# A change to a kernel

A Trainium2 kernel in Tile. Each change is traced through the code before it is run; then its result is given, and at the end why.

## The inputs

From the reference program:

~~~python
D_MODEL = 1024
BATCH = 1
SEQ = 256
DEPTH = 2
D_MIX = D_MODEL
HEAD_DIM = 64
A_HEADS = 6
A_DIM = A_HEADS * HEAD_DIM
IDX_HEADS = 4
IDX_DIM = 64
TOPK_MAX = 256
Q_BLOCK = 128
B_HEADS = 6
B_DK = 64
B_DV = 64
B_DIM = B_HEADS * B_DV
HGRN_CHUNK = 64
C_GROUPS = 4
C_DIM = D_MIX - A_DIM - B_DIM
C_GROUP_DIM = C_DIM // C_GROUPS
C_CHUNK = 128
ROPE_THETA = 10000.0
F_DENSE = 2816
N_EXPERTS = 8
TOP_K = 2
F_EXPERT = 3584
N_DENSE = (DEPTH + 1) // 2
N_MOE = DEPTH // 2
EPS = 1e-6
IN_WIDTHS = (A_DIM, HEAD_DIM, HEAD_DIM, IDX_HEADS * IDX_DIM, IDX_DIM, IDX_HEADS, B_HEADS * B_DK, B_HEADS * B_DK, B_HEADS * B_DV, B_HEADS * B_DV, 2 * C_DIM)
IN_DIM = sum(IN_WIDTHS)
kernel_name = "hybrid_dsa_hgrn2_gmlp_moe_block"
_drawn_inputs = setup_inputs
def setup_inputs(seed: int = 0) -> dict:
    key = jax.random.key(seed)
    ks = jax.random.split(key, 24)
    nrm = lambda k, shape, s: jax.random.normal(k, shape, jnp.float32) * s
    x = nrm(ks[0], (BATCH, SEQ, D_MODEL), 1.0)
    c = nrm(ks[1], (BATCH, D_MODEL), 1.0)
    offsets = jax.random.randint(ks[2], (BATCH, 1), 0, 4096, dtype=jnp.int32)
    positions = offsets + jnp.arange(SEQ, dtype=jnp.int32)[None, :]
    return {
        "x": x,
        "c": c,
        "positions": positions,
        "w_ada": nrm(ks[3], (DEPTH, D_MODEL, 6 * D_MODEL), 0.5 * D_MODEL ** -0.5),
        "b_ada": nrm(ks[4], (DEPTH, 6 * D_MODEL), 0.02),
        "g_norm_mix": 1.0 + nrm(ks[5], (DEPTH, D_MODEL), 0.02),
        "g_norm_ffn": 1.0 + nrm(ks[6], (DEPTH, D_MODEL), 0.02),
        "w_in": nrm(ks[7], (DEPTH, D_MODEL, IN_DIM), D_MODEL ** -0.5),
        "w_out": nrm(ks[8], (DEPTH, D_MIX, D_MODEL), D_MIX ** -0.5),
        "hgrn_lb_logits": nrm(ks[9], (DEPTH, B_HEADS * B_DK), 0.5),
        "hgrn_out_norm": 1.0 + nrm(ks[10], (DEPTH, B_DV), 0.02),
        "gmlp_vnorm_g": 1.0 + nrm(ks[11], (DEPTH, C_DIM), 0.02),
        "gmlp_vnorm_b": nrm(ks[12], (DEPTH, C_DIM), 0.02),
        "gmlp_w_s": nrm(ks[13], (DEPTH, C_GROUPS, C_CHUNK, C_CHUNK), C_CHUNK ** -0.5),
        "gmlp_b_s": 1.0 + nrm(ks[14], (DEPTH, C_GROUPS, C_CHUNK), 0.02),
        "ffn_w_gate": nrm(ks[15], (N_DENSE, D_MODEL, F_DENSE), D_MODEL ** -0.5),
        "ffn_w_up": nrm(ks[16], (N_DENSE, D_MODEL, F_DENSE), D_MODEL ** -0.5),
        "ffn_w_down": nrm(ks[17], (N_DENSE, F_DENSE, D_MODEL), F_DENSE ** -0.5),
        "moe_w_router": nrm(ks[18], (N_MOE, D_MODEL, N_EXPERTS), D_MODEL ** -0.5),
        "moe_w_gate": nrm(ks[19], (N_MOE, N_EXPERTS, D_MODEL, F_EXPERT), D_MODEL ** -0.5),
        "moe_w_up": nrm(ks[20], (N_MOE, N_EXPERTS, D_MODEL, F_EXPERT), D_MODEL ** -0.5),
        "moe_w_down": nrm(ks[21], (N_MOE, N_EXPERTS, F_EXPERT, D_MODEL), F_EXPERT ** -0.5),
        "g_final": 1.0 + nrm(ks[22], (D_MODEL,), 0.02),
    }
def setup_inputs(seed=0):
    import zlib
    import numpy as np
    out = dict(_drawn_inputs(seed))
    spreads = {}
    factors = {'g_norm_mix': 3.318,
     'g_norm_ffn': 3.084,
     'hgrn_out_norm': 7.275,
     'gmlp_vnorm_g': 8.0,
     'gmlp_vnorm_b': 23.982,
     'gmlp_b_s': 8.0,
     'g_final': 8.046}
    for name, (base, spread) in spreads.items():
        noise = np.random.default_rng([zlib.crc32(name.encode()), seed]).standard_normal(out[name].shape)
        drawn = base * np.exp(spread * noise) if base else spread * noise
        out[name] = __import__('jax').numpy.asarray(drawn.astype(out[name].dtype))
    for name, factor in factors.items():
        out[name] = (out[name] * factor).astype(out[name].dtype)
    return out
~~~

## The kernel

This version passes the check below. Parts that the changes do not touch are left out, as marked.

~~~python
import math
from contextlib import ExitStack
import concourse.bass as bass
import concourse.tile as tile
from concourse import mybir
from concourse._compat import with_exitstack
F32 = mybir.dt.float32
F32R = mybir.dt.float32r
BF16 = mybir.dt.bfloat16
I32 = mybir.dt.int32
U32 = mybir.dt.uint32
AF = mybir.ActivationFunctionType
OP = mybir.AluOpType
AX = mybir.AxisListType
PSUM = bass.MemoryType.PSUM
P = 128
S = 256
D = 1024
KC = D // P
NL = 2
F_DENSE = 2816
F_EXP = 3584
NE = 8
# ... lines 24 to 29 left out
GROUPS = "bf bg bq iq tb aq cu cv".split()
C_ID, C_TRI, C_ONE, C_IOTA = (P * i for i in range(4))
C_MEAN = 4 * P
C_I8 = C_MEAN + 1
C_HALF = C_I8 + NE
C_FRQ = C_HALF + 1
C_SGN = C_FRQ + 1
C_W = C_SGN + 1
F_SW32, F_SW64, F_INV, F_TRIL = (P * i for i in range(4))
F_RST = 4 * P
F_BLK = F_RST + S
F_W = F_BLK + 2
NEG = -1.0e30
ORDER = ["bf bg bq iq ada ada tb ada aq cu cv ada", "bf iq bq tb aq cu bg cv"]
# ... lines 44 to 51 stand in the diff
TWO_PI_A = 6.28125
TWO_PI_B = 0.0019350051879882812
TWO_PI_C = 2.0 * math.pi - TWO_PI_A - TWO_PI_B
@with_exitstack
def trunk(ctx: ExitStack, tc: tile.TileContext, I, out):
    nc = tc.nc
    V, A, G, T = nc.vector, nc.scalar, nc.gpsimd, nc.tensor
    base = ctx.enter_context(tc.tile_pool(name="base", bufs=1))
# ... lines 60 to 67 stand in the diff
    ps = ctx.enter_context(tc.tile_pool(name="ps", bufs=1, space=PSUM))
    def ph(name, w=512):
        return ps.tile([P, 512], F32, tag="ph", name=name, bufs=2)[:, :w]
    def pt(name, w=512):
        return ps.tile([P, 512], F32, tag="pt", name=name, bufs=2)[:, :w]
    def pb(name, w=512):
        return ps.tile([P, 512], F32, tag="pb", name=name, bufs=3)[:, :w]
    def pc(name, w=512):
        return ps.tile([P, 512], F32, tag="pc", name=name, bufs=1)[:, :w]
    late1 = hold.tile([P, 4096], F32, tag="late1", name="late1")
    late2 = hold.tile([P, 4096], F32, tag="late2", name="late2")
    def three(t, i, n=3):
        return t[:, i * S:(i + n) * S].rearrange("p (a s) -> p a s", a=n)
    qz_ = late1[:, :6 * S].rearrange("p (a e s) -> p a e s", a=3, e=2)
    hx_ = [three(late1, 6), three(late1, 9)]
    hb_ = three(late1, 12)
    cos_ = late1[:, 15 * S:]
    R_ = three(late2, 0, 6)
    lg_ = three(late2, 6, 6)
    vb_ = late2[:, 12 * S:15 * S].rearrange("p (t c) -> p t c", t=2)
    kB_ = late2[:, 15 * S:]
    def load_raw(src, name, cuts=1):
        n = 1
        for s in src.shape[1:]:
            n *= s
        t = rawp.tile([P, 4096], F32, tag="raw", name=name)
        v = t[:, :n]
        if len(src.shape) == 3:
            src = src.rearrange("p k n -> p (k n)")
        n //= cuts
        for i in range(cuts):
            nc.sync.dma_start(v[:, i * n:(i + 1) * n], src[:, i * n:(i + 1) * n])
        return v
    def late(ins):
        tc.keep_in_program_order(ins)
    def split(v, name, pin=False):
        n = v.shape[1]
        hi = wp.tile([P, 1024], F32R, tag="whi", name="h_" + name)[:, :n]
        lo = wp.tile([P, 1024], F32R, tag="wlo", name="l_" + name)[:, :n]
        A.copy(hi, v)
        x = V.tensor_tensor(lo, v, hi.bitcast(F32), op=OP.subtract)
        if pin:
            late(x)
        return hi, lo
    def mm3(o, a, b, first, last):
        T.matmul(o, a[0], b[0], start=first, stop=False)
        T.matmul(o, a[1], b[0], start=False, stop=False)
        T.matmul(o, a[0], b[1], start=False, stop=last)
    condb = fbase.tile([P, D], F32, name="condb")
    nc.sync.dma_start(condb, I["c"].to_broadcast([P, D]))
    bada = fbase.tile([P, NL, 48], F32, name="bada")
    A.dma_start(bada, I["b_ada"])
    gn = base.tile([P, 2 * NL + 1, KC], F32, name="gn")
    A.dma_start(gn, I["gn"])
    cst = base.tile([P, C_W], F32, name="cst")
    G.dma_start(cst, I["cst"])
    csf = fbase.tile([P, F_W], F32, name="csf")
    xT = base.tile([P, KC, S], F32, name="xT")
    A.dma_start(xT, I["xT"])
    posi = fp.tile([P, S], I32, tag="rz", name="posi", bufs=2)
    G.dma_start(posi, I["pos"].to_broadcast([P, S]))
    lbl = fbase.tile([P, NL, 3], F32, name="lbl")
    G.dma_start(lbl, I["lbl"])
    lmask = fbase.tile([P, len(FINE), 64], I32, name="lmask")
    gv = fbase.tile([P, NL, 2, 2], F32, name="gv")
    onorm = fbase.tile([P, NL], F32, name="onorm")
    wr = fbase.tile([P, KC, NE], F32, name="wr")
# ... lines 135 to 143 stand in the diff
    A.activation(condb, condb, AF.Silu)
    mods = [[(base if l else fbase).tile([P, KC], F32, name=f"mod{l}_{i}") for i in range(6)] for l in range(NL)]
    def ada(l, j):
        w = load_raw(I["w_ada"][l, j], f"ada{l}_{j}", 4 if l == 0 and j < 4 else 1)
        i, c = j // 2, 4 * (j % 2)
        m = mods[l][i]
        for q in range(4):
            sc = w[:, q * D:(q + 1) * D]
            V.tensor_tensor_reduce(sc, sc, condb, scale=1.0, scalar=0.0,
                                   op0=OP.mult, op1=OP.add, accum_out=m[:, c + q:c + q + 1])
        V.tensor_tensor(m[:, c:c + 4], m[:, c:c + 4], bada[:, l, 4 * j:4 * j + 4], op=OP.add)
    def ada_steps(l, j):
        w = load_raw(I["w_ada"][l, j], f"ada{l}_{j}")
# ... lines 157 to 159 left out
        for q in range(4):
            sc = w[:, q * D:(q + 1) * D]
            x = V.tensor_tensor_reduce(sc, sc, condb, scale=1.0, scalar=0.0,
                                       op0=OP.mult, op1=OP.add, accum_out=m[:, c + q:c + q + 1])
            late(x)
            if q < 3:
                yield
        V.tensor_tensor(m[:, c:c + 4], m[:, c:c + 4], bada[:, l, 4 * j:4 * j + 4], op=OP.add)
    def mod(l, i):
        return mods[l][i]
    class Norm:
        def __init__(self, name, bank=pc, tmp=None, direct=False):
            self.name, self.n, self.bank, self.route, self.direct = name, 0, bank, None, direct
            self.tmp = tmp or (lambda k: sml.tile([P, S], F32, tag="sq", name=f"sq{name}{k}", bufs=2))
        def mean(self, v, first, last):
            for t in range(2):
                T.matmul(self.acc[:, t:t + 1], v[:, t * P:(t + 1) * P], cst[:, C_MEAN:C_MEAN + 1],
                         start=first and t == 0, stop=last, skip_group_check=True)
        def square(self, k):
            first, last = self.n == 0, self.n == KC - 1
            if first:
                self.acc = self.bank("ms" + self.name)
            if first and not self.direct:
                s_ = self.sum = sml.tile([P, S], F32, tag="sqs", name="sqs" + self.name, bufs=1)
            else:
                s_ = self.tmp(k)
            A.activation(s_, xT[:, k], AF.Square)
            if self.direct:
                self.mean(s_, first, last)
            elif not first:
                V.tensor_tensor(self.sum, self.sum, s_, op=OP.add)
            if self.route is not None:
                for t in range(2):
                    T.matmul(self.acc[:, 8 + 8 * t:16 + 8 * t], xT[:, k, t * P:(t + 1) * P], self.route[:, k],
                             start=first and t == 0, stop=last, skip_group_check=True)
            if last and not self.direct:
                self.mean(self.sum, self.route is None, True)
            self.n += 1
        def rsqrt(self):
            return rsqrt(self.acc[:, 0:2], 2, self.name)
        def factor(self):
            y = self.rsqrt()
            rb = pb("rb" + self.name, S)
            for t in range(2):
                T.matmul(rb[:, t * P:(t + 1) * P], y[:, t:t + 1].to_broadcast([P, P]), ident, start=True, stop=True)
            return rb
    def norm_mod(norm, gain, sc, sh, name):
        rb = norm.factor()
        tc.no_sync_barrier()
        am = sml.tile([P, KC], F32, tag="am", name="am" + name)
        V.scalar_tensor_tensor(am, sc, 1.0, gain, op0=OP.add, op1=OP.mult)
        both = hold.tile([P, 2, KC, S], F32R, tag="hold", name="h" + name)
        hi, lo = both[:, 0], both[:, 1]
# ... lines 213 to 222 left out
        ang = sml.tile([P, S], F32, tag="sq", name="ang", bufs=2)
        n = sml.tile([P, S], F32, tag="sq", name="angn", bufs=2)
# ... lines 225 to 227 left out
        V.tensor_scalar(n, n, MAGIC, None, op0=OP.subtract)
# ... lines 229 to 233 left out
        A.activation(ct, ang, AF.Sin, scale=0.5)
        V.tensor_tensor(ct, ct, ct, op=OP.mult)
# ... lines 236 to 256 left out
    chosen, gated = set(), set()
    def tick(n=1):
        for _ in range(n):
# ... lines 260 to 267 left out
    early = {}
    def first_piece(w, ncol, name):
        early[name] = split(w[:, :D // ncol * ncol], f"{name}0")
    def pieces(w, ncol, name):
        kk = D // ncol
        for k in range(KC):
            if k % kk == 0:
                if k:
                    tick()
                piece = early.pop(name, None) or split(w[:, k * ncol:min(k + kk, KC) * ncol], f"{name}{k}")
            yield tuple(x[:, (k % kk) * ncol:(k % kk + 1) * ncol] for x in piece)
        tick()
    def proj_feat(w, h, ncol, name, put, late=False):
        bk = [pb(f"{name}p{c}") for c in range((ncol + S - 1) // S)]
        os = [bk[c // 2][:, (c % 2) * S:(c % 2) * S + S] for c in range(ncol // P)]
        rounds = (((0, 0), (1, 0)), ((0, 1),)) if late else (((0, 0), (1, 0), (0, 1)),)
        wks = pieces(w, ncol, name)
        for n, ij in enumerate(rounds):
# ... lines 286 to 290 left out
            for k, wk in enumerate(wks):
                for c, o in enumerate(os):
                    x, y = tuple(x[:, c * P:(c + 1) * P] for x in wk), (h[0][:, k], h[1][:, k])
                    for i, j in ij:
                        T.matmul(o, x[i], y[j], start=k + i + j + c % 2 == 0, stop=k == KC - 1 and j == 1,
                                 skip_group_check=True)
        for c, o in enumerate(os):
            put(c, o)
    def proj_tok(w, h, ncol, name, put):
        os = [pb(f"{name}p{t}", ncol) for t in range(2)]
# ... lines 301 to 327 left out
        for g2 in range(2):
# ... lines 329 to 340 left out
    def hgrn(l, qz, kkT, lf, at, vtok, sg, done):
# ... lines 342 to 357 left out
        V.tensor_tensor(bk, b, bk, op=OP.subtract)
# ... lines 359 to 422 left out
        for hp in range(3):
            o = bk[hp // 2][:, (hp % 2) * S:(hp % 2) * S + S]
            for e in range(2):
                rows = slice(64 * e, 64 * e + 64)
# ... lines 427 to 431 left out
            sq = sml.tile([P, S], F32, tag="sq", name=f"hsq{l}_{hp}", bufs=2)
# ... lines 433 to 438 left out
            rb = ph(f"hr{l}_{hp}", S)
# ... lines 440 to 446 left out
    def topk(l, R, kB, iws, bias):
        scores = {}
        for t in (1, 0):
# ... lines 450 to 452 left out
            for e in range(2):
                o = pt(f"ix{l}_{t}{e}").rearrange("p (a s) -> p a s", a=2)[:, :, :n]
                rows = slice(64 * e, 64 * e + 64)
# ... lines 456 to 459 left out
            sc = bias[t][:, :n]
# ... lines 461 to 475 left out
        def close(t):
            sc = scores[t]
# ... lines 478 to 488 left out
    def attend(l, t, R, kB, vtok, bias, oa):
# ... lines 490 to 499 left out
        sm = sml.tile([P, 6], F32, tag="sm", name=f"sm{l}_{t}")
        for e in range(2):
            hs = slice(3 * e, 3 * e + 3)
            rows = slice(64 * e, 64 * e + 64)
# ... lines 504 to 526 left out
        for e in range(2):
            rows = slice(64 * e, 64 * e + 64)
# ... lines 529 to 542 left out
    def mixers(l, h, adas, norm, nxt):
# ... lines 544 to 558 left out
        sg = fp.tile([P, 3, S], F32, tag="sg", name=f"sg{l}")
# ... lines 560 to 562 left out
        at = fp.tile([P, 2, 6, P], F32, tag="at", name=f"at{l}")
# ... lines 564 to 568 left out
        bias = [fp.tile([P, S], F32, tag="score", name=f"sc{l}_{t}", bufs=2) for t in range(2)]
# ... lines 570 to 596 left out
        def put_q(c, o):
            for e in range(2):
                rows = slice(64 * e, 64 * e + 64)
# ... lines 600 to 636 left out
        rest = [(j, ada_steps(l, j)) for j in adas]
# ... lines 638 to 642 left out
        def parts(ks, src, tags):
# ... lines 644 to 683 left out
    def accumulate(l, acc, mix, w, k):
# ... lines 685 to 689 left out
        for m in range(KC):
            o = acc[m % 4][:, (m // 4) * S:(m // 4) * S + S]
            sl = slice(m * P, m * P + P)
# ... lines 693 to 695 left out
    def add_gated(k, o, gate):
        V.scalar_tensor_tensor(xT[:, k], o, gate[:, k:k + 1], xT[:, k], op0=OP.mult, op1=OP.add)
# ... lines 698 to 702 left out
    def dense_ffn(h, gate, adas, norm, nxt):
        acc = [(ph, ph, pt, pt)[i](f"fa{i}") for i in range(4)]
        nf = F_DENSE // P
        def up(f):
# ... lines 707 to 728 left out
            ah = fp.tile([P, S], F32R, tag="score", name=f"fah{f}", bufs=2)
            al = sml.tile([P, S], F32R, tag="sq", name=f"fal{f}", bufs=2)
# ... lines 731 to 733 left out
        def down(f, w, ah, al):
            dn = split(w[:, 2 * D:3 * D], f"f{f}_2")
            for m in range(KC):
                o = acc[m % 4][:, (m // 4) * S:(m // 4) * S + S]
                sl = slice(m * P, m * P + P)
                first = f == 0 and m < 4
                T.matmul(o, dn[0][:, sl], ah, start=first, stop=False, skip_group_check=True)
                T.matmul(o, dn[1][:, sl], ah, start=False, stop=False, skip_group_check=True)
                T.matmul(o, dn[0][:, sl], al, start=False, stop=f == nf - 1, skip_group_check=True)
        prev = None
        na = len(adas)
        for f in range(nf):
# ... lines 746 to 748 left out
            prev = cur
# ... lines 750 to 752 left out
        down(nf - 1, *prev)
        for m in range(KC):
            add_gated(m, acc[m % 4][:, (m // 4) * S:(m // 4) * S + S], gate)
            norm.square(m)
    rt = {}
    def to_tokens(k):
        f, q = divmod(k, 4)
# ... lines 760 to 762 left out
        if q == 0:
            for t in range(2):
                rt["tok"][f, t] = ((ph, pt), (pt, pb))[f][t](f"ht{t}{f}")
        v = rt["v"][k // 6][:, k % 6]
        A.activation(v, xT[:, k], AF.Copy, scale=rt["am"][:, k:k + 1])
        for t in range(2):
            T.transpose(rt["tok"][f, t][:, q * P:(q + 1) * P], v[:, t * P:(t + 1) * P], ident)
    def warm(n, v):
        for _ in range(n):
            late(T.matmul(rt["idle"], ident, v, start=True, stop=True))
    def first_moe(norm):
        am = rt["am"] = base.tile([P, KC], F32, name="amr")
        V.scalar_tensor_tensor(am, mod(1, 4), 1.0, gn[:, 3], op0=OP.add, op1=OP.mult)
        o = pt("rsh", NE)
        v = fbase.tile([P, KC, NE], F32, name="rshk")
        V.tensor_tensor(v, wr, mod(1, 3).unsqueeze(2).to_broadcast([P, KC, NE]), op=OP.mult)
        u = fbase.tile([P, NE], F32, name="rshs")
        V.tensor_reduce(u, v.rearrange("p k e -> p e k"), axis=AX.X, op=OP.add)
        T.matmul(o, ones, u, start=True, stop=True)
        sh = rt["shift"] = base.tile([P, NE], F32, name="rshift")
        V.tensor_copy(sh, o)
# ... lines 784 to 805 stand in the diff
            for i in range(cuts):
                nc.sync.dma_start(t[:, i * n:(i + 1) * n], src[:, i * n:(i + 1) * n])
            return t
        weights = {}
        last = [(NE - 1, NB - 1, n) for n in "gud"] + [(NE - 1, NB - 2, "d")]
        def block(e, fb, n):
            if (e, fb, n) in weights:
                return weights.pop((e, fb, n))
# ... lines 814 to 822 stand in the diff
        lgs = mp.tile([P, 2, NE], F32, name="lgs")
        for t in range(2):
# ... lines 825 to 834 stand in the diff
        m8 = mp.tile([P, 2, 8], F32, name="rm8")
        ix = mp.tile([P, 2, 8], U32, name="rix")
        ixf = mp.tile([P, 2, 2], F32, name="rixf")
        wt = mp.tile([P, 2, 2], F32, name="rwt")
        oh = mp.tile([P, 2, NE], F32, name="roh")
        both = mp.tile([P, 2, NE], F32, name="rboth")
        i8 = cst[:, C_I8:C_I8 + NE]
        for t in range(2):
            V.max(m8[:, t], lgs[:, t])
            V.max_index(ix[:, t], m8[:, t], lgs[:, t])
        V.tensor_copy(ixf, ix[:, :, 0:2])
        i8b = i8.unsqueeze(1).to_broadcast([P, 2, NE])
        V.tensor_tensor(mask, i8b, ixf[:, :, 0:1].to_broadcast([P, 2, NE]), op=OP.is_equal)
        V.tensor_tensor(oh, i8b, ixf[:, :, 1:2].to_broadcast([P, 2, NE]), op=OP.is_equal)
        V.tensor_tensor(both, mask, oh, op=OP.add)
        pos = pc("pos", 2 * NE).rearrange("p (t e) -> p t e", t=2)
        tri = cst[:, C_TRI:C_TRI + P]
        T.matmul(pos[:, 0], tri, both[:, 0], start=True, stop=True)
        T.matmul(pos[:, 1], tri, both[:, 1], start=True, stop=False)
# ... lines 854 to 871 stand in the diff
        most = mp.tile([P, 1], F32, name="most")
        mosti = mp.tile([P, 1], I32, name="mosti")
        def gates():
            V.tensor_scalar(wt[:, :, 0], wt[:, :, 1], 1.0, None, op0=OP.add)
            V.reciprocal(wt[:, :, 0], wt[:, :, 0])
            V.tensor_tensor(wt[:, :, 1], wt[:, :, 1], wt[:, :, 0], op=OP.mult)
            for t in range(2):
                V.tensor_scalar(gate[:, t], mask[:, t], wt[:, t, 0:1], None, op0=OP.mult)
                V.scalar_tensor_tensor(gate[:, t], oh[:, t], wt[:, t, 1:2], gate[:, t], op0=OP.mult, op1=OP.add)
            n = pb("counts", NE)
            T.matmul(n, ones, both[:, 0], start=True, stop=False)
# ... lines 883 to 982 stand in the diff
        todo = []
        prev = None
# ... lines 985 to 1068 stand in the diff
    for k in range(KC):
        norm.square(k)
    for j in range(4):
        ada(0, j)
    for i, n in enumerate(ORDER[0].split()[:2]):
        g = GROUPS.index(n)
        win[0, g] = load_raw(I[f"w_in{g}"][0], f"win0_{g}", 4 if i == 0 else 1)
    for t, n in ((csf, "csf"), (lmask, "lmask"), (gv, "gv"), (onorm, "onorm"), (wr, "wr")):
        nc.sync.dma_start(t, I[n])
    for l in range(NL):
        h = norm_mod(norm, gn[:, l], mod(l, 1), mod(l, 0), f"m{l}")
        norm = Norm(f"f{l}", ph)
        mixers(l, h, list(range(4, 10)) if l == 0 else list(range(ADA1, 12)), norm,
               (lambda: [w_ffn(f) for f in range(2)]) if l == 0 else ahead_moe)
        if l == 0:
            h = norm_mod(norm, gn[:, 2 + l], mod(l, 4), mod(l, 3), f"f{l}")
            norm = Norm("m1", direct=True)
            dense_ffn(h, mod(l, 5), [(0, 10), (0, 11)] + [(1, j) for j in range(ADA1)], norm, lambda: ahead(1))
    front.close()
    moe(norm)
def constants():
# ... lines 1090 to 1094 left out
    c[:, C_MEAN] = 1.0 / D
# ... lines 1096 to 1098 left out
    c[:, C_I8:C_I8 + NE] = np.arange(NE)
# ... lines 1100 to 1112 left out
        same = i[:, None] // (2 * w) == t[None] // (2 * w)
        m[:, li] = same & (i[:, None] % (2 * w) < w)
    return c, f, m
def layout(x, c, positions, w_ada, b_ada, g_norm_mix, g_norm_ffn, w_in, w_out, hgrn_lb_logits, hgrn_out_norm,
# ... lines 1117 to 1122 left out
    a["xT"] = ac(x[0].T.reshape(KC, P, S).transpose(1, 0, 2))
    a["c"] = ac(c)
    a["pos"] = ac(positions.reshape(1, S))
    a["w_ada"] = ac(w_ada.reshape(NL, D, 12, 4, P).transpose(0, 2, 4, 3, 1).reshape(NL, 12, P, 4 * D))
    a["b_ada"] = ac(b_ada.reshape(NL, 48, P).transpose(2, 0, 1))
    g = np.concatenate([g_norm_mix, g_norm_ffn, g_final[None]])
    a["gn"] = ac(g.reshape(2 * NL + 1, KC, P).transpose(2, 0, 1))
    a["lbl"] = ac(hgrn_lb_logits.reshape(NL, 3, P).transpose(2, 0, 1))
# ... lines 1131 to 1134 left out
    for i, gr in enumerate(groups):
        w = np.concatenate(gr, 2)
        a[f"w_in{i}"] = ac(w.reshape(NL, KC, P, -1).transpose(0, 2, 1, 3))
    w = w_out.reshape(NL, KC, P, D)[:, [3, 4, 5, 6, 7, 0, 1, 2]]
    a["w_out"] = ac(w.reshape(NL, 2, 4, P, D).transpose(0, 1, 3, 2, 4).reshape(NL, 2, P, 4096))
    a["gv"] = ac(np.stack([gmlp_vnorm_g, gmlp_vnorm_b], 1).reshape(NL, 2, 2, P).transpose(3, 0, 1, 2))
    a["gbs"] = ac(gmlp_b_s.reshape(NL, 4, 1, P))
    a["gw"] = ac(gmlp_w_s.transpose(0, 3, 1, 2))
    nf = F_DENSE // P
    fg, fu = (w[0].reshape(KC, P, nf, P).transpose(2, 1, 0, 3).reshape(nf, P, D) for w in (ffn_w_gate, ffn_w_up))
    a["ffn"] = ac(np.concatenate([fg, fu, ffn_w_down[0].reshape(nf, P, D)], 2))
    a["wr"] = ac(moe_w_router[0].reshape(KC, P, NE).transpose(1, 0, 2))
    nb = F_EXP // 512
    for n, w in (("mg", moe_w_gate), ("mu", moe_w_up)):
        a[n] = ac(w[0].reshape(NE, KC, P, nb, 512).transpose(0, 3, 2, 1, 4))
    a["md"] = ac(moe_w_down[0].reshape(NE, nb, 4, P, D).transpose(0, 1, 3, 2, 4))
    return a
def kernel(**inputs):
    import numpy as _np
    import concourse.bacc as _bacc
# ... lines 1155 to 1166 stand in the diff
~~~

## The check

Each version is built for the chip and then run in the instruction-level simulator with its race detector on. The run must end, and the outputs must be finite and agree with the reference within bounds. A version can fail by a data race, a semaphore race, a deadlock, NaN or inf, wrong values, a read of memory that it has not written, or a refusal by the build. The simulator fills memory that was never written with NaN and refuses most reads of bytes that still belong to an earlier tile. Tile gives a tile its slot at its first write; tiles of one tag take their slots in the order in which the code first writes them, while other ready work may be reordered; a deadlock over slots is found when the kernel is built. The race detector takes semaphore waits and drains, with what follows from them, as order. Queue order serves between TensorE's matmuls and transposes, except in the row-tile case below; on another engine it does not order a compute instruction's write after an earlier compute instruction's read, whatever the distance. It also counts as data races, when nothing orders them, two engines on one PSUM bank and 32-partition quadrant, reads included; two matmuls from different row tiles of one tiling mode into one bank and quadrant; and two Pool instructions in which different Q7 cores both read or both write the same 16 partitions, the cores being counted from each operand's start partition. A wait on an engine's compute instruction covers its earlier compute instructions. Most reads of SBUF or PSUM bytes last written under another tensor's name are refused, padding included.

## Change 1, to the kernel above

~~~diff
--- before.py
+++ after.py
@@ -44,8 +44,8 @@
 AHEAD = 3
 ADA1 = 11
 PRIORITY = {"hgrn": 60}
-SPARE = (7, 15)
-CYCLE = "raw hold late1 raw raw late2 raw".split()
+CYCLE = "raw hold late1 raw raw late2 raw sp0 sp1 sp2".split()
+CAP = 96
 NEXT = 4
 SENT = -3.0e38
 MAGIC = 12582912.0
@@ -60,8 +60,8 @@
     rawp = ctx.enter_context(tc.tile_pool(name="rawp", bufs=4))
     hold = ctx.enter_context(tc.tile_pool(name="hold", bufs=1))
     tiny = ctx.enter_context(tc.tile_pool(name="tiny", bufs=2))
-    wp = ctx.enter_context(tc.tile_pool(name="wp", bufs=4))
     front = ctx.enter_context(ExitStack())
+    wp = front.enter_context(tc.tile_pool(name="wp", bufs=4))
     fbase = front.enter_context(tc.tile_pool(name="fbase", bufs=1))
     fp = front.enter_context(tc.tile_pool(name="fp", bufs=1))
     sml = front.enter_context(tc.tile_pool(name="sml", bufs=2))
@@ -135,9 +135,9 @@
     ident = cst[:, C_ID:C_ID + P]
     ones = cst[:, C_ONE:C_ONE + P]
     iota = cst[:, C_IOTA:C_IOTA + P]
-    def rsqrt(x, n, name):
-        a = tiny.tile([P, n], F32, tag=f"rs_a{n}", name="rsa" + name)
-        y = tiny.tile([P, n], F32, tag=f"rs_y{n}", name="rsy" + name)
+    def rsqrt(x, n, name, pool=tiny):
+        a = pool.tile([P, n], F32, tag=f"rs_a{n}", name="rsa" + name)
+        y = pool.tile([P, n], F32, tag=f"rs_y{n}", name="rsy" + name)
         V.tensor_scalar(a, x, EPS, None, op0=OP.add)
         G.tensor_tensor(y, a, cst[:, C_HALF:C_HALF + 1].to_broadcast([P, n]), op=OP.pow)
         return y
@@ -784,22 +784,17 @@
         norm.route = sml.tile([P, KC, NE], F32, name="rw", bufs=1)
         V.tensor_tensor(norm.route, wr, am.unsqueeze(2).to_broadcast([P, KC, NE]), op=OP.mult)
     def ahead_moe():
-        w = load_raw(I["mg"][0, 0], "mg0_0")
-        early["w"] = w
-        early["g0_0_0"] = split(w[:, :1024], "g0_0_0")
+        early["w"] = load_raw(I["mg"][0, 0], "mg0_0")
     def moe(norm):
         NB = F_EXP // 512
         mst = ctx.enter_context(ExitStack())
         mp = mst.enter_context(tc.tile_pool(name="mp", bufs=1, reuse_waits="tile"))
         loads = []
         def load(src, name, cuts=1):
-            n = len(loads)
+            tag = CYCLE[len(loads) % len(CYCLE)]
             loads.append(name)
-            if n in SPARE:
-                t = mp.tile([P, 4096], F32, tag="spare", name=name)
-            else:
-                tag = CYCLE[(n - sum(x < n for x in SPARE)) % len(CYCLE)]
-                t = (rawp if tag == "raw" else hold).tile([P, 4096], F32, tag=tag, name=name)
+            pool = rawp if tag == "raw" else mp if tag[:2] == "sp" else hold
+            t = pool.tile([P, 4096], F32, tag=tag, name=name)
             if len(src.shape) == 3:
                 src = src.rearrange("p k n -> p (k n)")
             n = 4096 // cuts
@@ -814,9 +809,8 @@
             return load(I["m" + n][e, fb], f"m{n}{e}_{fb}", 4 if (e, fb, n) in last else 1)
         weights[0, 0, "g"] = early.pop("w")
         loads.append("mg0_0")
-        for x in "u0 g1 u1 d0 g2 u2 d1".split():
+        for x in "u0 g1 u1 d0 g2 u2 d1 g3 u3".split():
             weights[0, int(x[1]), x[0]] = block(0, int(x[1]), x[0])
-        perm = {}
         rt["idle"] = pb("idle", P)
         warm(WARM, norm.sum[:, :P])
         y = norm.rsqrt()
@@ -825,10 +819,10 @@
             V.scalar_tensor_tensor(lgs[:, t], norm.acc[:, 8 + 8 * t:16 + 8 * t], y[:, t:t + 1], rt["shift"],
                                    op0=OP.mult, op1=OP.add)
         tc.no_sync_barrier()
-        def select(e, first, name):
-            s = mp.tile([P, 2, P], F32R, tag="sel", name="sel" + name)
+        def select(at, e, n, name):
+            s = mp.tile([P, 2, P], F32, tag="sel", name="sel" + name, bufs=2)[:, :, :n]
             for t in range(2):
-                V.tensor_scalar(s[:, t], iota, float(first), posm[:, t, e:e + 1], op0=OP.add, op1=OP.is_equal)
+                V.tensor_scalar(s[:, t], iota[:, :n], at[:, t, e:e + 1], None, op0=OP.is_equal)
             return s
         mask = mp.tile([P, 2, NE], F32, name="mask")
         gate = mp.tile([P, 2, NE], F32, name="gate")
@@ -854,18 +848,17 @@
         T.matmul(pos[:, 1], ones, both[:, 0], start=False, stop=True)
         posm = mp.tile([P, 2, NE], F32, name="posm")
         V.tensor_scalar(posm, both, -4096.0, 4096.0, op0=OP.mult, op1=OP.add)
-        hth = mp.tile([P, 2, D], F32R, name="hth")
-        htl = mp.tile([P, 2, D], F32R, name="htl")
+        ht = mp.tile([P, 2, D], F32, name="ht")
         for f in range(2):
             for t in range(2):
                 o, sl = rt["tok"][f, t], slice(512 * f, 512 * f + 512)
-                A.activation(hth[:, t, sl], o, AF.Copy, scale=y[:, t:t + 1])
-                x = V.scalar_tensor_tensor(htl[:, t, sl], o, y[:, t:t + 1], hth[:, t, sl].bitcast(F32),
-                                           op0=OP.mult, op1=OP.subtract)
-                late(x)
+                if f == 0 or t == 0:
+                    A.activation(ht[:, t, sl], o, AF.Copy, scale=y[:, t:t + 1])
+                else:
+                    V.tensor_scalar(ht[:, t, sl], o, y[:, t:t + 1], None, op0=OP.mult)
             if f == 0:
                 V.tensor_tensor(posm, posm, pos[:, 0:2], op=OP.add)
-                first = select(0, 0, "e0")
+                first = select(posm, 0, CAP, "e0")
         V.tensor_tensor(wt[:, :, 1], m8[:, :, 1], m8[:, :, 0], op=OP.subtract)
         A.activation(wt[:, :, 1], wt[:, :, 1], AF.Exp)
         A.preload_act_table_set("silu_and_others")
@@ -883,100 +876,151 @@
             T.matmul(n, ones, both[:, 1], start=False, stop=True)
             V.tensor_reduce(most, n, axis=AX.X, op=OP.max)
             V.tensor_copy(mosti, most)
+        g5m = mp.tile([P, 512], F32, name="g5m")
+        g5x = mp.tile([P, S], F32, name="g5x")
+        grow = mp.tile([P, D], F32, name="grow")
+        xtok = mp.tile([P, 2, D], F32, name="xtok")
+        def rows(o, col, n, w):
+            k = 0
+            for j in range(n):
+                ps_ = slice(j * P // n, (j + 1) * P // n)
+                for i in range(w // P):
+                    T.matmul(o[ps_, i * P:(i + 1) * P], col[:, k:k + 1].to_broadcast([P, P // n]), ident,
+                             start=True, stop=True, skip_group_check=True)
+                    k += 1
+        def row_steps():
+            def gated():
+                o = pc("g5")
+                rows(o, mod(1, 5), 2, 512)
+                A.copy(g5m, o)
+                o = pb("g5x", S)
+                rows(o, mod(1, 5), 4, S)
+                V.tensor_copy(g5x, o)
+            def final(f):
+                o = pc(f"gf{f}")
+                rows(o, gn[:, 4, 4 * f:4 * f + 4], 1, 512)
+                A.copy(grow[:, f * 512:f * 512 + 512], o)
+            def tokens(t):
+                for f in range(2):
+                    o = (pc, pb)[f](f"xt{t}{f}")
+                    for q in range(4):
+                        T.transpose(o[:, q * P:(q + 1) * P], xT[:, 4 * f + q, t * P:(t + 1) * P], ident)
+                    (A.copy, V.tensor_copy)[f](xtok[:, t, f * 512:f * 512 + 512], o)
+            return [gated, lambda: tokens(0), lambda: tokens(1), lambda: final(0), lambda: final(1)]
         def gather4(s, f, name, bank=pc):
-            o = bank(f"ga{name}_{f}")
+            n = s.shape[2]
+            o = bank(f"ga{name}_{f}", 4 * n)
             for q in range(4):
-                k, n = 4 * f + q, 0
+                k = 4 * f + q
                 for t in range(2):
-                    for part in (hth, htl):
-                        T.matmul(o[:, q * P:(q + 1) * P], part[:, t, k * P:(k + 1) * P], s[:, t],
-                                 start=n == 0, stop=n == 3)
-                        n += 1
+                    T.matmul(o[:, q * n:(q + 1) * n], ht[:, t, k * P:(k + 1) * P], s[:, t], start=t == 0, stop=t == 1)
             return o.rearrange("p (k s) -> p k s", k=4)
-        def slot_gate(s, e, name):
-            o = pc("sg" + name, 1)
+        def gated_sel(at, e, n, first, name):
+            s = mp.tile([P, 2, P], F32, tag="selg", name="selg" + name, bufs=2)
+            r = P // n
+            i = iota[:, first:first + n]
+            if r > 1:
+                i = i.unsqueeze(1).to_broadcast([P, r, n])
             for t in range(2):
-                T.matmul(o, s[:, t].bitcast(F32), gate[:, t, e:e + 1], start=t == 0, stop=t == 1)
-            g = mp.tile([P, 1], F32, tag="sgate" + name[0], name="sgs" + name, bufs=4)
-            V.tensor_copy(g, o)
+                v = s[:, t].rearrange("p (r n) -> p r n", r=r) if r > 1 else s[:, t]
+                V.tensor_scalar(v, i, at[:, t, e:e + 1], gate[:, t, e:e + 1], op0=OP.is_equal, op1=OP.mult)
+            return s
+        def scatter_mat(ss, name):
+            o = pc("sm" + name, len(ss) * S)
+            for i, s in enumerate(ss):
+                for t in range(2):
+                    T.transpose(o[:, i * S + t * P:i * S + (t + 1) * P], s[:, t], ident)
+            g = mp.tile([P, 2, S], F32, tag="scat", name="scat" + name)[:, :len(ss)]
+            A.copy(g.rearrange("p a s -> p (a s)"), o)
             return g
-        def scatter_mat(s, name):
-            o = pc("sm" + name, S)
-            for t in range(2):
-                T.transpose(o[:, t * P:(t + 1) * P], s[:, t].bitcast(F32), ident)
-            g = (mp.tile([P, S], F32R, tag="scat", name="scat" + name) if name[0] == "e" else
-                 mp.tile([P, 512], F32R, tag="atl", name="scat" + name, bufs=2)[:, :S])
-            A.copy(g, o)
-            return g
-        def scatter2(y, g, f, name, bank=pc, norm=None):
-            o = bank(f"sc{name}_{f}")
-            for i in range(2):
-                m = 2 * f + i
-                for n in range(2):
-                    T.matmul(o[:, i * S:(i + 1) * S], y[:, n, m * P:(m + 1) * P], g, start=n == 0, stop=n == 1)
-            for i in range(2):
-                add_gated(2 * f + i, o[:, i * S:(i + 1) * S], mod(1, 5))
-                if norm:
-                    norm.square(2 * f + i)
+        def add_tok(t, f, o):
+            x = xtok[:, t, f * 512:f * 512 + 512]
+            V.tensor_tensor(x, x, o, op=OP.add)
+        def scatter(ys, g, t, name):
+            ym, yx = ys
+            os = [(pc, pb)[f](f"sc{name}{t}{f}") for f in range(2)]
+            ts = slice(t * P, t * P + P)
+            for f in range(2):
+                r = slice(64 * f, 64 * f + 64)
+                T.matmul(os[f], g[r, 0, ts], ym[r], start=True, stop=False, skip_group_check=True)
+            for n, j in enumerate((0, 2, 1, 3)):
+                r = slice(32 * j, 32 * j + 32)
+                T.matmul(os[j // 2][:, (j % 2) * S:(j % 2) * S + S], g[r, 1, ts], yx[r],
+                         start=False, stop=n > 1, skip_group_check=True)
+            for f in range(2):
+                add_tok(t, f, os[f])
         sels, hgs = {}, {}
         def gather_steps(e):
             def start():
-                sels[e] = select(e, 0, f"e{e}") if e else first
-                if e % 2:
-                    if not perm:
-                        perm["t"] = mp.tile([P, 4096], F32R, tag="spare", name="perm")
-                    hgs[e] = tuple(perm["t"][:, i:i + 1024].rearrange("p (k s) -> p k s", k=KC) for i in (2048, 3072))
-                else:
-                    hgs[e] = (mp.tile([P, KC, P], F32R, tag="hgh", name=f"hgh{e}"),
-                              mp.tile([P, KC, P], F32R, tag="hgl", name=f"hgl{e}"))
+                sels[e] = select(posm, e, CAP, f"e{e}") if e else first
+                hgs[e] = mp.tile([P, KC, CAP], F32, tag="hg", name=f"hg{e}", bufs=2)
             def half(f):
                 o = gather4(sels[e], f, f"e{e}", pc if e else pb)
                 for q in range(4):
                     k = 4 * f + q
                     sh = mod(1, 3)[:, k:k + 1]
-                    A.activation(hgs[e][0][:, k], o[:, q], AF.Identity, bias=sh)
-                    V.scalar_tensor_tensor(hgs[e][1][:, k], o[:, q], sh, hgs[e][0][:, k].bitcast(F32),
-                                           op0=OP.add, op1=OP.subtract)
+                    if q % 2:
+                        V.tensor_scalar(hgs[e][:, k], o[:, q], sh, None, op0=OP.add)
+                    else:
+                        A.activation(hgs[e][:, k], o[:, q], AF.Identity, bias=sh)
             return [start, lambda: half(0), lambda: half(1)]
+        def half(w, hg, name, bank):
+            o = bank("p" + name, S)
+            for k in range(KC):
+                for j in range(2):
+                    T.matmul(o[64 * j:64 * j + 64], hg[:, k, :64], w[:, k * 512 + j * S:k * 512 + j * S + S],
+                             start=k == 0, stop=k == KC - 1, skip_group_check=True)
+            return o
+        def rest(wg, wu, hg, name):
+            o = ph("r" + name, S)
+            for k in range(KC):
+                for j in range(4):
+                    w = (wu, wg)[j // 2]
+                    c = k * 512 + (j % 2) * S
+                    T.matmul(o[32 * j:32 * j + 32], hg[:, k, 64:CAP], w[:, c:c + S],
+                             start=k == 0, stop=k == KC - 1, skip_group_check=True)
+            return o
         def act(pg, pu, name):
-            a = mp.tile([P, 512], F32, tag="mact", name="a" + name, bufs=1)
+            a = mp.tile([P, S], F32, tag="mact", name="a" + name, bufs=2)
             A.activation(a, pg, AF.Silu)
             V.tensor_tensor(a, a, pu, op=OP.mult)
             return a
-        def half(w, hg, name, bank):
-            o = bank("p" + name)
-            for k in range(KC):
-                if k % 2 == 0:
-                    piece = early.pop(f"{name}_{k}", None) or split(w[:, k * 512:(k + 2) * 512], f"{name}_{k}")
-                hi, lo = (x[:, (k % 2) * 512:(k % 2) * 512 + 512] for x in piece)
-                mm3(o, (hg[0][:, k], hg[1][:, k]), (hi, lo), k == 0, k == KC - 1)
-            return o
-        def act_t(a, name):
-            o = pb("t" + name)
-            for c in range(4):
+        def act_rest(o, name):
+            a = mp.tile([P, S], F32, tag="ract", name="ar" + name, bufs=2)[:64]
+            A.activation(a, o[64:], AF.Silu)
+            V.tensor_tensor(a, a, o[:64], op=OP.mult)
+            return a
+        def act_t(a, ar, name):
+            o = pt("t" + name, 384)
+            for c in range(2):
                 T.transpose(o[:, c * P:(c + 1) * P], a[:, c * P:(c + 1) * P], ident)
-            ah = mp.tile([P, 512], F32R, tag="ath", name="ath" + name, bufs=2)
-            al = mp.tile([P, 512], F32R, tag="atl", name="atl" + name, bufs=2)
-            A.copy(ah, o)
-            V.tensor_tensor(al, o, ah.bitcast(F32), op=OP.subtract)
-            return ah, al
-        def down(e, fb, at, dn):
+            for c in range(2):
+                T.transpose(o[:, S + c * 64:S + c * 64 + 64], ar[:, c * P:(c + 1) * P], ident[:64, :64])
+            at = mp.tile([P, 384], F32, tag="at", name="at" + name, bufs=2)
+            A.copy(at, o)
+            return at
+        def down(e, fb, at, dn, dx):
             w = block(e, fb, "d")
-            for c in range(4):
-                hi, lo = split(w[:, c * D:(c + 1) * D], f"d{e}_{fb}_{c}")
-                sl = slice(c * P, c * P + P)
-                for f in range(2):
-                    ws = slice(f * 512, f * 512 + 512)
-                    mm3(dn[f], (at[0][:, sl], at[1][:, sl]), (hi[:, ws], lo[:, ws]),
-                        fb == 0 and c == 0, fb == NB - 1 and c == 3)
-        def finish(dn, g, name):
-            y = perm["t"][:, :2048].rearrange("p (a d) -> p a d", a=2)
-            for f in range(2):
-                sl = slice(f * 512, f * 512 + 512)
-                A.activation(y[:, 0, sl], dn[f], AF.Copy, scale=g)
-                V.scalar_tensor_tensor(y[:, 1, sl], dn[f], g, y[:, 0, sl].bitcast(F32),
-                                       op0=OP.mult, op1=OP.subtract)
-            return y
+            for part in range(2):
+                for i in range(4):
+                    j, c = divmod(i, 2)
+                    first, end = fb == 0 and i == 0, fb == NB - 1 and i == 3
+                    if part == 0:
+                        for f in range(2):
+                            T.matmul(dn[64 * f:64 * f + 64], at[:, c * P + j * 64:c * P + j * 64 + 64],
+                                     w[:, i * D + f * 512:i * D + f * 512 + 512], start=first, stop=end,
+                                     skip_group_check=True)
+                    else:
+                        for q in range(4):
+                            T.matmul(dx[32 * q:32 * q + 32], at[:, S + c * 64 + j * 32:S + c * 64 + j * 32 + 32],
+                                     w[:, i * D + q * S:i * D + q * S + S], start=first, stop=end,
+                                     skip_group_check=True)
+        def finish(dn, dx, name):
+            ym = mp.tile([P, 512], F32, tag="ym", name="ym" + name)
+            yx = mp.tile([P, S], F32, tag="yx", name="yx" + name)
+            V.tensor_tensor(ym, dn, g5m, op=OP.mult)
+            V.tensor_tensor(yx, dx, g5x, op=OP.mult)
+            return ym, yx
         for step in gather_steps(0):
             with tc.high_priority(offset=100):
                 step()
@@ -985,84 +1029,103 @@
         for b in range(NE * NB + 1):
             e, fb = divmod(b, NB)
             if b < NE * NB:
+                if b == 1:
+                    todo += row_steps()
                 if fb == NEXT and e + 1 < NE:
                     todo += gather_steps(e + 1)
                 if fb == 0:
                     hg = hgs[e]
-                    if e:
-                        sg = slot_gate(sels[e], e, f"e{e}")
-                pg = half(block(e, fb, "g"), hg, f"g{e}_{fb}", ph)
+                wg = block(e, fb, "g")
+                pg = half(wg, hg, f"g{e}_{fb}", ph)
             if prev:
-                at = act_t(prev[2], f"{prev[0]}_{prev[1]}")
+                at = act_t(prev[2], prev[3], f"{prev[0]}_{prev[1]}")
             if b < NE * NB:
-                pu = half(block(e, fb, "u"), hg, f"u{e}_{fb}", pt)
+                wu = block(e, fb, "u")
+                pu = half(wu, hg, f"u{e}_{fb}", pt)
                 a = act(pg, pu, f"{e}_{fb}")
+                ar = act_rest(rest(wg, wu, hg, f"{e}_{fb}"), f"{e}_{fb}")
                 if not b:
                     gates()
-                    sg = slot_gate(sels[e], e, f"e{e}")
             if prev:
                 if fb == NEXT:
-                    sm = scatter_mat(sels[e], f"e{e}")
+                    sm = scatter_mat([gated_sel(posm, e, 64, 0, f"m{e}"), gated_sel(posm, e, 32, 64, f"x{e}")], f"e{e}")
                 if prev[1] == 0:
-                    dn = [pb(f"dn{prev[0]}_{f}") for f in range(2)]
-                down(prev[0], prev[1], at, dn)
+                    dn, dx = pb(f"dn{prev[0]}"), pb(f"dx{prev[0]}", S)
+                down(prev[0], prev[1], at, dn, dx)
                 if prev[1] == NB - 1 and prev[0] < NE - 1:
-                    y = finish(dn, prev[3], f"e{prev[0]}")
-                    todo = [lambda f=f, y=y, sm=sm, n=prev[0]: scatter2(y, sm, f, f"e{n}")
-                            for f in range(4)] + todo
+                    y = finish(dn, dx, f"e{prev[0]}")
+                    todo = [lambda t=t, y=y, sm=sm, n=prev[0]: scatter(y, sm, t, f"e{n}") for t in range(2)] + todo
             if todo:
                 todo.pop(0)()
             if b < NE * NB:
-                prev = (e, fb, a, sg)
+                prev = (e, fb, a, ar)
         rv = nc.values_load(mosti[0:1, 0:1], min_val=0, max_val=S)
-        with tc.If(rv > P):
-            overflow(select, gather4, slot_gate, scatter_mat, scatter2, act, finish, mp)
-        y = finish(dn, prev[3], f"e{NE - 1}")
-        sq = rawp.tile([P, 4096], F32, tag="raw", name="sqfin")
-        norm = Norm("fin", pb, lambda k: sq[:, k * S:(k + 1) * S], True)
-        for f in range(4):
-            scatter2(y, sm, f, f"e{NE - 1}", (ph, pt)[f % 2], norm)
-        rb = norm.factor()
+        with tc.If(rv > CAP):
+            overflow(CAP, select, gather4, gated_sel, scatter_mat, add_tok, rows, posm, mp)
+            with tc.If(rv > CAP + P):
+                overflow(CAP + P, select, gather4, gated_sel, scatter_mat, add_tok, rows, posm, mp)
+        y = finish(dn, dx, f"e{NE - 1}")
+        ss = mp.tile([P, 2], F32, name="ss")
         fo = rawp.tile([P, 4096], F32, tag="raw", name="fo")
-        for k in range(KC):
-            o = fo[:, k * S:(k + 1) * S]
-            V.scalar_tensor_tensor(o, xT[:, k], gn[:, 4, k:k + 1], rb, op0=OP.mult, op1=OP.mult)
-            nc.sync.dma_start(out[:, k], o)
+        for t in range(2):
+            scatter(y, sm, t, f"e{NE - 1}")
+            x, o = xtok[:, t], fo[:, t * D:(t + 1) * D]
+            A.activation(o, x, AF.Square, scale=1.0 / 32, accum_out=ss[:, t:t + 1])
+            r = rsqrt(ss[:, t:t + 1], 1, f"fin{t}", mp)
+            for f in range(2):
+                sl = slice(f * 512, f * 512 + 512)
+                V.scalar_tensor_tensor(o[:, sl], x[:, sl], r, grow[:, sl], op0=OP.mult, op1=OP.mult)
+                nc.sync.dma_start(out[t, :, sl], o[:, sl])
         mst.close()
-    def overflow(select, gather4, slot_gate, scatter_mat, scatter2, act, finish, mp):
+    def overflow(first, select, gather4, gated_sel, scatter_mat, add_tok, rows, posm, mp):
+        pm = mp.tile([P, 2, NE], F32, tag="pmo", name=f"pmo{first}")
+        room = mp.tile([P, 4096], F32, tag="sp0", name=f"room{first}")
+        V.tensor_scalar(pm, posm, float(-first), None, op0=OP.add)
+        g5, hg, y = (room[:, i * D:(i + 1) * D] for i in range(3))
+        hg = hg.rearrange("p (k s) -> p k s", k=KC)
+        a, at = (room[:, 3 * D + i * 512:3 * D + i * 512 + 512] for i in range(2))
+        for f in range(2):
+            o = ph(f"g5o{first}_{f}")
+            rows(o, mod(1, 5)[:, 4 * f:4 * f + 4], 1, 512)
+            A.copy(g5[:, f * 512:f * 512 + 512], o)
         for e in range(NE):
-            s = select(e, P, f"o{e}")
-            hg = mp.tile([P, KC, P], F32, tag="hgh", name=f"ohg{e}")
+            n = f"o{first}_{e}"
+            s = select(pm, e, P, n)
             for f in range(2):
-                o = gather4(s, f, f"o{e}")
+                o = gather4(s, f, n)
                 for q in range(4):
                     k = 4 * f + q
                     A.activation(hg[:, k], o[:, q], AF.Identity, bias=mod(1, 3)[:, k:k + 1])
-            g, sm = slot_gate(s, e, f"o{e}"), scatter_mat(s, f"o{e}")
-            dn = [bank(f"odn{e}") for bank in (ph, pt)]
+            sm = scatter_mat([gated_sel(pm, e, P, 0, n)], n)
+            dn = [bank("dn" + n) for bank in (ph, pt)]
             for fb in range(F_EXP // 512):
-                name = f"o{e}_{fb}"
+                name = f"{n}_{fb}"
                 v = []
-                for n, src, bank in (("g", I["mg"], ph), ("u", I["mu"], pt)):
-                    w = load_raw(src[e, fb], f"m{n}{name}")
-                    o = bank(f"p{n}{name}")
+                for m, src, bank in (("g", I["mg"], ph), ("u", I["mu"], pt)):
+                    w = load_raw(src[e, fb], f"m{m}{name}")
+                    o = bank(f"p{m}{name}")
                     for k in range(KC):
                         T.matmul(o, hg[:, k], w[:, k * 512:(k + 1) * 512], start=k == 0, stop=k == KC - 1)
                     v.append(o)
-                a = act(v[0], v[1], name)
+                A.activation(a, v[0], AF.Silu)
+                V.tensor_tensor(a, a, v[1], op=OP.mult)
                 o = pc("t" + name)
                 for c in range(4):
                     T.transpose(o[:, c * P:(c + 1) * P], a[:, c * P:(c + 1) * P], ident)
-                at = mp.tile([P, 512], F32, tag="ath", name="ath" + name, bufs=2)
                 A.copy(at, o)
                 w = load_raw(I["md"][e, fb], f"md{name}")
                 for c in range(4):
                     for f in range(2):
                         T.matmul(dn[f], at[:, c * P:(c + 1) * P], w[:, c * D + f * 512:c * D + f * 512 + 512],
                                  start=fb == 0 and c == 0, stop=fb == F_EXP // 512 - 1 and c == 3)
-            y = finish(dn, g, f"o{e}")
-            for f in range(4):
-                scatter2(y, sm, f, f"o{e}")
+            for f in range(2):
+                sl = slice(f * 512, f * 512 + 512)
+                V.tensor_tensor(y[:, sl], dn[f], g5[:, sl], op=OP.mult)
+            for t in range(2):
+                for f in range(2):
+                    o = pc(f"sc{n}{t}{f}")
+                    T.matmul(o, sm[:, 0, t * P:(t + 1) * P], y[:, f * 512:f * 512 + 512], start=True, stop=True)
+                    add_tok(t, f, o)
     ropet["t"] = rope_tables()
     lower_bounds()
     norm = Norm("m0")
@@ -1155,12 +1218,12 @@
     import concourse.tile as _tile
     from concourse.bass_utils import run_bass_kernel_spmd as _run
     arrays = layout(**{k: _np.asarray(v) for k, v in inputs.items()})
-    nc = _bacc.Bacc("TRN2", target_bir_lowering=False, num_devices=1)
+    nc = _bacc.Bacc("TRN2", target_bir_lowering=False, num_devices=1, dynamic_dma_scratch_size=4096)
     args = {k: nc.dram_tensor(f"in_{k}_dram", v.shape, mybir.dt.from_np(v.dtype), kind="ExternalInput").ap()
             for k, v in arrays.items()}
-    out = nc.dram_tensor("out_0_dram", (P, KC, S), F32, kind="ExternalOutput").ap()
+    out = nc.dram_tensor("out_0_dram", (2, P, D), F32, kind="ExternalOutput").ap()
     with _tile.TileContext(nc, schedule_with_timeline_sim=True) as tc:
         trunk(tc, args, out)
     r = _run(nc, [{f"in_{k}_dram": v for k, v in arrays.items()}], core_ids=[0])
     o = r.results[0]["out_0_dram"]
-    return _np.ascontiguousarray(o.transpose(2, 1, 0)).reshape(1, S, D)
+    return _np.ascontiguousarray(o).reshape(1, S, D)
~~~

### Trace

1. The diff in order.
   - Constants: `SPARE` goes. `CYCLE` gets ten tags, with `sp0 sp1 sp2` in `mp`. `CAP = 96`.
   - `wp` (tags `whi`, `wlo`, bufs 4) moves into `front`, which closes before `moe`.
   - `rsqrt` takes a pool.
   - `ahead_moe` keeps only the load. `load` chooses its pool by tag. Two more blocks, g3 and u3, are preloaded.
   - `select` gives fp32, n columns, bufs 2. `hth`/`htl` become one fp32 `ht`.
   - New: `g5m`, `g5x`, `grow`, `xtok`, `rows`, `row_steps`, `gated_sel`, `scatter`, `rest`, `act_rest`.
   - `half`, `down`, `act_t` and `finish` are rewritten for 64 + 32 slots with column tiles.
   - The main loop has `dn` and `dx` in one `pb` bank each.
   - Two nested overflow passes, a token-major tail, a smaller DMA scratch and an `out` of shape (2, P, D).

2. Is `split` used after `front.close()`? In the new `moe` code `half` and `down` read `w` directly, and the overflow uses `load_raw` only. `early["w"]` is written in `ahead_moe` and popped in `moe`. No later reader of `wp` remains in the printed lines.

3. Load slots. `mg0_0` is load 0 and counts as `raw`. The nine preloads take indices 1 to 9: hold, late1, raw, raw, late2, raw, sp0, sp1, sp2. `raw` holds four tiles (0, 3, 4, 6), equal to its bufs. Load 10 (d2) is `raw` and needs `mg0_0` released, whose readers are `half` and `rest` of b=0. Index 10 is asked for in `down` of fb=2, at b=3, long after. `hold` and `late*` come from the same pool as before.

4. Routing. `first` is written after `posm` gets `pos`, before gather. `select` compares iota columns 0..95 with `posm`. `gather4` fills 4·96 = 384 fp32 columns, 1536 bytes, inside one bank. For each q the t=0 matmul starts and t=1 stops before the next q starts, so a cleared bit harms no open group. ScalarE and VectorE alternate on that bank; Tile serializes engines on one bank.

5. `half`: for k=0, j=0 writes partitions 0..63 and j=1 writes 64..127, K=128, M=64. `first_mm` clears only the written quadrants, as the Trainium skill's PSUM page states, so the two interleaved groups do not clear each other. k=7 stops both. These are column tiles over the full 128 rows, so no two row tiles meet. `rest` does the same with four 32-wide column tiles: partitions 0..63 hold the up half, 64..127 the gate half.

6. `act_rest`: `A.activation(a, o[64:], AF.Silu)` puts partitions 64..127 into a tile at 0..63, then VectorE multiplies by `o[:64]`. One PSUM input, and starts are quadrant multiples. `act_t`: the full `a` transposes put hidden block c for both j at columns c·128 + j·64. The `ar` transposes (K=64, row tile 0) put theirs at 256 + c·64 + j·32. `down` reads exactly these for i=2j+c, against weight rows of chunk i. Values match: i=0 is j=0,c=0; i=3 is j=1,c=1.

7. `down`: `dn` halves f are at partitions 64f, `dx` quarters q at 32q. `first` is only fb=0,i=0, `end` only fb=6,i=3. Every matmul has K=128. Separate quadrants, separate bits. `finish` multiplies by `g5m` and `g5x`, made at b=1 by `rows` with the same layout, before the first `finish` at b=7. `dn` and `dx` hold two of three `pb` slots; the third serves `g5x`, `xt` and `sc` tiles, each read out by a copy or add.

8. `scatter`: the contraction is over slot partitions. Loop by hand for t=0:
   - f=0: `g[0:64, 0, ts]`, `ym[0:64]` to `os[0]` (`pc`), all 512 columns, row tile 0 of 64.
   - f=1: rows 64..127 to `os[1]` (`pb`).
   - j=0: `g[0:32, 1, ts]`, `yx[0:32]` to `os[0]` columns 0..255, row tile 0 of 32.
   - j=2: rows 64..95 to `os[1]` columns 0..255.
   - j=1: rows 32..63 to `os[0]` columns 256..511, row tile 32.
   - j=3: rows 96..127 to `os[1]` columns 256..511.

   The stationary slice has 128 columns, so every output covers all four quadrants.

9. Do j=0 and j=1 meet in one bank with nothing between them? Both write `os[0]`, one 2 KiB bank, every quadrant, from row tiles 0 and 32 of the same 32-row mode. The columns are disjoint, but the collision rule on the Trainium skill's PSUM page goes by bank and quadrant, and it says different row tiles may not access one bank at the same time; software must order them.

10. Could the interleaving `(0, 2, 1, 3)` close it? It puts one matmul, j=2 on row tile 64, between the two. That is queue distance, not a wait: j=2 carries no dependency on j=0, and j=1 waits only for the same operands `g` and `yx`, already met. The Trainium skill's tensor-engine page describes matmuls in distinct row groups as running concurrently, about 4 ns apart. Pairwise completion order does not prevent overlap. Tile gives two TensorE instructions queue order only, which does not suffice across row tiles; its advice is a PSUM tile per row tile. No VectorE read stands between: `add_tok` comes after all six matmuls.

11. Is the 64-row matmul f=0 against j=0 or j=1 also a race? Those are different tiling modes, so the detector's rule does not name them. j=2 against j=3 in `os[1]` repeats the fault of step 9.

12. Is `scatter` certainly run? At b=7 `prev` is (0, 6), so `finish` runs and two `scatter` calls go to the front of `todo`; the first is popped in the same trip. It recurs for every expert and at the tail, independent of data.

13. Remaining. Tail: `Square` with scale 1/32 gives x²/1024 summed, hence the mean; `r` is [P,1] fp32; two halves are stored per token tile; the return reshape agrees. Overflow uses K=128 matmuls only, and `room` is written before it is read. SBUF space: `wp` leaves 32 KiB, `hth`/`htl` fall from 16 to 8 KiB, the spares rise from 16 to 48, and the scratch shrinks. The total cannot be formed with the left-out lines.

14. Weighing: the row-tile pair in `scatter` is met on every schedule, since no printed line puts a semaphore between j=0 and j=1. A refusal for space would come earlier but has no printed support. The values look right if the writes were ordered. The forecast is a data race on the PSUM bank of `os[0]`, first in expert 0's scatter.

Verdict before the run: it fails with a data race (chance of passing: 19 in 100).

### Result

The version deadlocked.

~~~text
DeadlockException: Deadlock detected!
Tile scato96_0_12524 (needed by I-12473, BassTileConditionalBlock from kernel.py::1063) is waiting for a slot of tag 'scat' of pool 'mp' (bufs=1); all of that tag's slots are held by scate7_12166.
If the tiles on a line above must be live at the same time, raise bufs= for their tag or give some of them another tag.
  line 1225, in kernel: with _tile.TileContext(nc, schedule_with_timeline_sim=True) as tc:
~~~

## Trying a fix

The message says that `scato96_0`, needed by the conditional block, waits for the one slot of tag `scat` in `mp`, held by `scate7`. At b=53 `scatter_mat` writes `scate7`, and its readers are the two tail `scatter` calls, placed after `tc.If(rv > CAP)`. The block is scheduled as one unit and contains the first write of `scato96_0`; it also first writes `pc` tiles, and the tail `scatter` calls first write theirs after it in the code, so the release it needs lies behind it. The change made `overflow` share the tag: the old code gave names not starting with `e` the tag `atl`. Both nested passes need a slot that no tail reader holds. Tag `mact` has two [P, 256] slots, last read by `act_t` at b=56, exactly the one-part size. The other printed `mp` tags used in `overflow` have no earlier tile read after it.

~~~diff
--- before.py
+++ after.py
@@ -931,5 +931,6 @@
                 for t in range(2):
                     T.transpose(o[:, i * S + t * P:i * S + (t + 1) * P], s[:, t], ident)
-            g = mp.tile([P, 2, S], F32, tag="scat", name="scat" + name)[:, :len(ss)]
+            tag, bufs = ("scat", 1) if len(ss) == 2 else ("mact", 2)
+            g = mp.tile([P, len(ss), S], F32, tag=tag, name="scat" + name, bufs=bufs)
             A.copy(g.rearrange("p a s -> p (a s)"), o)
             return g
~~~

Only `overflow` passes one part, so its tiles take the idle `mact` slots and the block no longer waits on `scate7`. No pool grows: 256 fp32 columns fit the existing slots. The tail keeps `dn` and `dx` in `pb`, a tag the block never takes. The build should finish. The row-tile writes of j=0 and j=1 into `os[0]`, hidden until now, remain unordered, and a race report there is the likely end. Chance of passing: 17 in 100.

The patched version read memory that it had not written, or went out of bounds.

~~~text
RuntimeError: Attempt to read data for sbuf tensor hg1_6544 (id: 715) accessed memory that's potentially conflicting with
  - xg0_5503 (line 761, id: 643)
~~~

### A second try, on top of the first

The deadlock is gone; the fault it hid now shows. The read of `hg1_6544` meets bytes last written as `xg0_5503`. One `todo` entry is popped per trip. The change queues five row steps at b=1. At b=4 two remain, so b=4 and b=5 pop `final` and b=6 pops only expert 1's `start`. At b=7, `half` reads `hgs[1]` before either gather half has run, and two `scatter` calls then go in front of them. Expert 1 needs trips 4 to 6. Only `gated` and `tokens` must precede b=7; `final` serves the tail, and trips 9 and 10 are free. Later experts get their three trips. The unordered row tiles of trace step 9, in `scatter`, come next, so j=1 and j=3 get PSUM tiles of their own.

~~~diff
--- before.py
+++ after.py
@@ -941,14 +941,17 @@
             ym, yx = ys
             os = [(pc, pb)[f](f"sc{name}{t}{f}") for f in range(2)]
+            ox = [(ph, pt)[f](f"sx{name}{t}{f}", S) for f in range(2)]
             ts = slice(t * P, t * P + P)
             for f in range(2):
                 r = slice(64 * f, 64 * f + 64)
                 T.matmul(os[f], g[r, 0, ts], ym[r], start=True, stop=False, skip_group_check=True)
-            for n, j in enumerate((0, 2, 1, 3)):
+            for j in (0, 2, 1, 3):
                 r = slice(32 * j, 32 * j + 32)
-                T.matmul(os[j // 2][:, (j % 2) * S:(j % 2) * S + S], g[r, 1, ts], yx[r],
-                         start=False, stop=n > 1, skip_group_check=True)
+                o = ox[j // 2] if j % 2 else os[j // 2][:, :S]
+                T.matmul(o, g[r, 1, ts], yx[r], start=j % 2 == 1, stop=True, skip_group_check=True)
             for f in range(2):
                 add_tok(t, f, os[f])
+                x = xtok[:, t, f * 512 + S:f * 512 + 512]
+                V.tensor_tensor(x, x, ox[f], op=OP.add)
         sels, hgs = {}, {}
         def gather_steps(e):
@@ -1032,5 +1035,7 @@
             if b < NE * NB:
                 if b == 1:
-                    todo += row_steps()
+                    todo += row_steps()[:3]
+                if b == NB + 2:
+                    todo += row_steps()[3:]
                 if fb == NEXT and e + 1 < NE:
                     todo += gather_steps(e + 1)
~~~

`start` and both halves of expert 1 now fall on b=4, 5 and 6, and the two `final` steps on b=9 and 10, before expert 2's steps at b=11. In `scatter` each bank sees one row tile per mode; `ox` takes `ph` and `pt` slots whose earlier tiles are read out by then, so eight banks still suffice. SBUF does not grow. What remains is a detector that also compares the 64-row matmul with the 32-row one, or a fault not yet reached. Chance of passing: 66 in 100.

The patched version passed the check.

The pass confirms the slot and `todo` repairs for the simulator; the patched version was not run on a chip. Both are cured: overflow takes idle `mact` slots, and expert 1's gathers precede their reader. The `ox` hunk was not run alone, so neither the race nor its cure is proven. Each `scatter` now takes two more PSUM tiles and two more VectorE adds. Popping two steps per trip is another place to mend the queue.

## Why change 1 failed

A conditional block is ordered as one unit, and a slot comes free only after the last reader of its tile. Tiles whose last read has to come after the block must therefore not hold every slot of a tag in which the block first writes a tile of its own. The tag split in the old `scatter_mat` protected these lines.

The second fault has its own rule: a queue drained once per trip must reach a tile's writers before the first read of the tile. Here `half` reads before the pop at the end of its trip, so the writers must be popped in an earlier trip.

On a chip. The build stops while the instructions are being ordered, so no program exists and nothing reaches a chip.

The trace in hindsight. Step 13 stopped short. What it says of the overflow holds, but it passed the overflow with "K=128 matmuls only, and `room` is written before it is read" and never asked which tags overflow shares with tiles live across the `If`. Step 1 did not list `scat`. The removed `if name[0] == "e" else` in `scatter_mat`, beside the tail's use of `sm`, showed the lost separation before the run. Step 14's forecast of a data race was not what the run gave: the build stopped first, and of the refusals a build can give the step weighed only one for space, not a deadlock over slots.

The row-tile suspicion of steps 8 to 12 was never run alone. The first patch left those matmuls as they were, but its run stopped on the read of `hg1_6544`, which the code places before the first `scatter`. The patched version puts j=1 and j=3 in PSUM tiles of their own, so its pass neither proves nor refutes the race.

Step 7 followed only `gated`, which does run at b=1, and no step counted the pops that follow. Eight steps against six trips, b=1 to b=6, would have shown that expert 1's gathers come too late.

To carry over. When a change merges tags that a conditional expression kept apart, list the tiles of that tag still to be read after a conditional block, and check whether the block itself needs a slot of it. When it adds steps to a queue, count the pops up to the first reader of what the queued steps write.
